# Q/K RMS normalisation: moving the inverse root from a two-step ScalarE sequence to a ScalarE Sqrt plus a VectorE reciprocal

A Trainium2 kernel in raw Bass, reviewed for correctness before it was run.

## The reference

~~~python
import jax, jax.numpy as jnp
from jax import lax
import numpy as np
D_MODEL = 1024
BATCH = 1
SEQ = 1024
DEPTH = 2
CHUNK = 64
BRANCH_WIDTH = D_MODEL // 2
N_BRANCHES = 4
HEAD_DIM = 64
N_Q_HEADS = BRANCH_WIDTH // HEAD_DIM
N_KV_HEADS = 2
Q_PER_KV = N_Q_HEADS // N_KV_HEADS
KV_WIDTH = N_KV_HEADS * HEAD_DIM
WINDOW = 128
WINDOW_CHUNKS = WINDOW // CHUNK
ROPE_THETA = 10000.0
POOL_WINDOWS = (2, 4, 8, 16)
N_POOL_GROUPS = len(POOL_WINDOWS)
POOL_GROUP = BRANCH_WIDTH // N_POOL_GROUPS
SGU_CHUNK = 128
N_SGU_GROUPS = 4
SGU_GROUP = BRANCH_WIDTH // N_SGU_GROUPS
CONV_WIDTH = 31
EPS = 1e-6
_SIZES = (
    BRANCH_WIDTH, KV_WIDTH, KV_WIDTH, BRANCH_WIDTH,
    BRANCH_WIDTH, BRANCH_WIDTH,
    BRANCH_WIDTH, BRANCH_WIDTH, BRANCH_WIDTH,
    BRANCH_WIDTH, BRANCH_WIDTH, BRANCH_WIDTH,
    N_BRANCHES * D_MODEL,
)
IN_WIDTH = int(sum(_SIZES))
SPLIT_POINTS = tuple(int(v) for v in np.cumsum(_SIZES)[:-1])
kernel_name = "hybrid_parallel_gated_streaming_block"
def rms_norm(x, g):
    xf = x.astype(jnp.float32)
    y = xf * lax.rsqrt(jnp.mean(xf * xf, axis=-1, keepdims=True) + EPS)
    return (y * g.astype(jnp.float32)).astype(x.dtype)
def layer_norm(x, g, b):
    xf = x.astype(jnp.float32)
    mu = jnp.mean(xf, axis=-1, keepdims=True)
    xc = xf - mu
    y = xc * lax.rsqrt(jnp.mean(xc * xc, axis=-1, keepdims=True) + EPS)
    return (y * g.astype(jnp.float32) + b.astype(jnp.float32)).astype(x.dtype)
def rope_tables(seq):
    pos = jnp.arange(seq, dtype=jnp.float32)
    inv = 1.0 / (ROPE_THETA ** (jnp.arange(0, HEAD_DIM, 2, dtype=jnp.float32) / HEAD_DIM))
    ang = pos[:, None] * inv[None, :]
    return jnp.cos(ang), jnp.sin(ang)
def apply_rope(x, cos, sin):
    xf = x.astype(jnp.float32)
    x1, x2 = jnp.split(xf, 2, axis=-1)
    c = cos[None, :, None, :]
    s = sin[None, :, None, :]
    return jnp.concatenate([x1 * c - x2 * s, x2 * c + x1 * s], axis=-1).astype(x.dtype)
def window_attention(q, k, v, sinks):
    B, S = q.shape[0], q.shape[1]
    nc = S // CHUNK
    qb = q.reshape(B, nc, CHUNK, N_KV_HEADS, Q_PER_KV, HEAD_DIM)
    pad = ((0, 0), ((WINDOW_CHUNKS - 1) * CHUNK, 0), (0, 0), (0, 0))
    kp = jnp.pad(k, pad).reshape(B, nc + WINDOW_CHUNKS - 1, CHUNK, N_KV_HEADS, HEAD_DIM)
    vp = jnp.pad(v, pad).reshape(B, nc + WINDOW_CHUNKS - 1, CHUNK, N_KV_HEADS, HEAD_DIM)
    kb = jnp.concatenate([kp[:, i:i + nc] for i in range(WINDOW_CHUNKS)], axis=2)
    vb = jnp.concatenate([vp[:, i:i + nc] for i in range(WINDOW_CHUNKS)], axis=2)
    scale = HEAD_DIM ** -0.5
    s = jnp.einsum('bcqhgd,bckhd->bchgqk', qb, kb,
                   preferred_element_type=jnp.float32) * scale
    key_chunk = (jnp.arange(nc)[:, None] - (WINDOW_CHUNKS - 1)
                 + (jnp.arange(WINDOW) // CHUNK)[None, :])
    valid = key_chunk >= 0
    s = jnp.where(valid[None, :, None, None, None, :], s, -jnp.inf)
    sink = sinks.astype(jnp.float32).reshape(N_KV_HEADS, Q_PER_KV)[None, None, :, :, None, None]
    m = jnp.maximum(jnp.max(s, axis=-1, keepdims=True), sink)
    p = jnp.exp(s - m)
    p = p / (jnp.sum(p, axis=-1, keepdims=True) + jnp.exp(sink - m))
    o = jnp.einsum('bchgqk,bckhd->bcqhgd', p.astype(vb.dtype), vb)
    return o.reshape(B, S, N_Q_HEADS * HEAD_DIM)
def multiscale_pool(p, w_mix, scale):
    B, S, C = p.shape
    pf = p.astype(jnp.float32)
    cs = jnp.cumsum(pf, axis=1)
    t = jnp.arange(1, S + 1, dtype=jnp.float32)
    outs = []
    for gi, w in enumerate(POOL_WINDOWS):
        lo, hi = gi * POOL_GROUP, (gi + 1) * POOL_GROUP
        c = cs[..., lo:hi]
        lag = jnp.pad(c, ((0, 0), (w, 0), (0, 0)))[:, :S]
        mean = (c - lag) / jnp.minimum(t, float(w))[None, :, None]
        outs.append(mean - pf[..., lo:hi])
    pooled = jnp.stack(outs, axis=2).astype(p.dtype)
    mixed = jnp.einsum('bsgc,gcd->bsgd', pooled, w_mix).reshape(B, S, C)
    return mixed * scale
def spatial_gating(u, v, ln_g, ln_b, w_s, b_s):
    B, S, C = u.shape
    v = layer_norm(v, ln_g, ln_b)
    n = S // SGU_CHUNK
    vb = v.reshape(B, n, SGU_CHUNK, N_SGU_GROUPS, SGU_GROUP)
    blk = jnp.arange(SGU_CHUNK) // CHUNK
    mask = blk[None, :] <= blk[:, None]
    w = jnp.where(mask[None], w_s, jnp.zeros_like(w_s))
    mixed = jnp.einsum('gij,bnjgc->bnigc', w, vb) + b_s.T[None, None, :, :, None]
    return u * mixed.reshape(B, S, C)
def conformer_conv(a, b, conv_w, conv_b, ln_g, ln_b):
    h = a * jax.nn.sigmoid(b)
    C = h.shape[-1]
    h = lax.conv_general_dilated(h, conv_w[:, None, :].astype(h.dtype), window_strides=(1,),
                                 padding=[(CONV_WIDTH - 1, 0)],
                                 dimension_numbers=('NWC', 'WIO', 'NWC'),
                                 feature_group_count=C) + conv_b
    h = layer_norm(h, ln_g, ln_b)
    return jax.nn.silu(h)
def hybrid_layer(x, cos, sin, norm_g, w_in, q_norm_g, k_norm_g, attn_sinks, pool_mix, pool_scale,
                 sgu_ln_g, sgu_ln_b, sgu_w, sgu_b, conv_w, conv_b, conv_ln_g, conv_ln_b,
                 w_branch, w_out):
    B, S, D = x.shape
    h = rms_norm(x, norm_g)
    proj = h @ w_in
    (q, k, v, z_a, p_in, z_b, u, v_sgu, z_c, glu_a, glu_b, z_d,
     merge) = jnp.split(proj, SPLIT_POINTS, axis=-1)
    q = apply_rope(rms_norm(q.reshape(B, S, N_Q_HEADS, HEAD_DIM), q_norm_g), cos, sin)
    k = apply_rope(rms_norm(k.reshape(B, S, N_KV_HEADS, HEAD_DIM), k_norm_g), cos, sin)
    v = v.reshape(B, S, N_KV_HEADS, HEAD_DIM)
    o_a = window_attention(q, k, v, attn_sinks)
    o_b = multiscale_pool(p_in, pool_mix, pool_scale)
    o_c = spatial_gating(u, v_sgu, sgu_ln_g, sgu_ln_b, sgu_w, sgu_b)
    o_d = conformer_conv(glu_a, glu_b, conv_w, conv_b, conv_ln_g, conv_ln_b)
    branches = jnp.stack([o_a * jax.nn.silu(z_a), o_b * jax.nn.silu(z_b),
                          o_c * jax.nn.silu(z_c), o_d * jax.nn.silu(z_d)], axis=2)
    branch_out = jnp.einsum('bsnw,nwd->bsnd', branches, w_branch)
    gates = jax.nn.sigmoid(merge.reshape(B, S, N_BRANCHES, D))
    mixed = jnp.sum(gates * branch_out, axis=2)
    return x + mixed @ w_out
def setup_inputs(seed: int = 0) -> dict:
    key = jax.random.key(seed)
    ks = jax.random.split(key, 20)
    f32 = jnp.float32
    nrm = lambda k, shape, s: jax.random.normal(k, shape, f32) * s
    L, W = DEPTH, BRANCH_WIDTH
    return {
        "x": nrm(ks[0], (BATCH, SEQ, D_MODEL), 1.0),
        "norm_g": 1.0 + nrm(ks[1], (L, D_MODEL), 0.05),
        "w_in": nrm(ks[2], (L, D_MODEL, IN_WIDTH), D_MODEL ** -0.5),
        "q_norm_g": 1.0 + nrm(ks[3], (L, HEAD_DIM), 0.05),
        "k_norm_g": 1.0 + nrm(ks[4], (L, HEAD_DIM), 0.05),
        "attn_sinks": nrm(ks[5], (L, N_Q_HEADS), 0.5),
        "pool_mix": nrm(ks[6], (L, N_POOL_GROUPS, POOL_GROUP, POOL_GROUP), POOL_GROUP ** -0.5),
        "pool_scale": 1.0 + nrm(ks[7], (L, W), 0.1),
        "sgu_ln_g": 1.0 + nrm(ks[8], (L, W), 0.05),
        "sgu_ln_b": nrm(ks[9], (L, W), 0.02),
        "sgu_w": nrm(ks[10], (L, N_SGU_GROUPS, SGU_CHUNK, SGU_CHUNK), SGU_CHUNK ** -0.5),
        "sgu_b": 1.0 + nrm(ks[11], (L, N_SGU_GROUPS, SGU_CHUNK), 0.1),
        "conv_w": nrm(ks[12], (L, CONV_WIDTH, W), CONV_WIDTH ** -0.5),
        "conv_b": nrm(ks[13], (L, W), 0.02),
        "conv_ln_g": 1.0 + nrm(ks[14], (L, W), 0.05),
        "conv_ln_b": nrm(ks[15], (L, W), 0.02),
        "w_branch": nrm(ks[16], (L, N_BRANCHES, W, D_MODEL), W ** -0.5),
        "w_out": nrm(ks[17], (L, D_MODEL, D_MODEL), D_MODEL ** -0.5),
    }
def reference(x, norm_g, w_in, q_norm_g, k_norm_g, attn_sinks, pool_mix, pool_scale,
              sgu_ln_g, sgu_ln_b, sgu_w, sgu_b, conv_w, conv_b, conv_ln_g, conv_ln_b,
              w_branch, w_out):
    cos, sin = rope_tables(x.shape[1])
    h = x
    for l in range(DEPTH):
        h = hybrid_layer(h, cos, sin, norm_g[l], w_in[l], q_norm_g[l], k_norm_g[l], attn_sinks[l],
                         pool_mix[l], pool_scale[l], sgu_ln_g[l], sgu_ln_b[l], sgu_w[l], sgu_b[l],
                         conv_w[l], conv_b[l], conv_ln_g[l], conv_ln_b[l], w_branch[l], w_out[l])
    return h
_drawn_inputs = setup_inputs
def setup_inputs(seed=0):
    import zlib
    import numpy as np
    out = dict(_drawn_inputs(seed))
    spreads = {}
    factors = {'q_norm_g': 8.0,
     'k_norm_g': 8.0,
     'attn_sinks': 8.0,
     'sgu_ln_g': 3.358,
     'sgu_ln_b': 7.84,
     'conv_b': 5.627,
     'conv_ln_g': 3.896,
     'conv_ln_b': 8.0}
    for name, (base, spread) in spreads.items():
        noise = np.random.default_rng([zlib.crc32(name.encode()), seed]).standard_normal(out[name].shape)
        drawn = base * np.exp(spread * noise) if base else spread * noise
        out[name] = __import__('jax').numpy.asarray(drawn.astype(out[name].dtype))
    for name, factor in factors.items():
        out[name] = (out[name] * factor).astype(out[name].dtype)
    return out
~~~

## The kernel before

This version passed the check below.

Parts that the change does not touch are left out, as marked.

~~~python
from contextlib import ExitStack
import concourse.bass as bass
from concourse import mybir
from concourse.alu_op_type import AluOpType as ALU
F32 = mybir.dt.float32
F32R = mybir.dt.float32r
ACT = mybir.ActivationFunctionType
AX = mybir.AxisListType
P = 128
LAYERS = 2
D = 1024
SEQ = 1024
W = 512
HD = 64
CHUNK = 64
NCHUNK = SEQ // CHUNK
KT = D // P
WT = W // P
TT = SEQ // P
HALF = 512
TAPS = 31
PADC = TAPS + 1
SW = PADC + SEQ
POOL_W = (2, 4, 8, 16)
POOL_PAD = 16
PW = POOL_PAD + SEQ
EPS = 1e-6
SCALE = HD ** -0.5
NEG = -1e30
UK = 4
UW = UK * P
RAWS = 6
SLOTS = 4
WARMUP = 18
C_G = 0
C_CW = C_G + KT
C_CB = C_CW + WT * TAPS
C_CLG = C_CB + WT
C_CLB = C_CLG + WT
C_PS = C_CLB + WT
C_SG = C_PS + WT
C_SB = C_SG + WT
C_SINK = C_SB + WT
C_QL = C_SINK + 8
C_QH = C_QL + 1
C_KA = C_QH + 1
C_KB = C_KA + 1
C_N = C_KB + 1
R_BS, R_N = 0, W
MAXS, NMAX, SDIFF, PSUM_, ESINK, DEN, RDEN = range(7)
PLAIN = (("VS", 8),)
STAGES = (("KV", 1), ("Q", 2), ("U", 2), ("ZC", 2), ("MC", 4), ("GLU", 4), ("ZA", 2), ("MA", 4), ("P", 2), ("ZB", 2), ("MB", 4),
          ("ZD", 2), ("MD", 4), ("O", 4))
MERGES = ("MC", "MA", "MB", "MD")
GATES = ("ZC", "ZA", "ZB", "ZD")
PROD = ("p1", "p6", "p5", "p7", "p2", "p3", "p4")
BLOCKS = ("B11", "B12", "B22", "B21")
BANK_OF = {"p1": "a", "p6": "b", "p5": "c", "p7": "d", "p2": "a", "p3": "c", "p4": "d",
           "B11": "b", "B12": "a", "B22": "c", "B21": "d"}
TAKEN_BEFORE = {"p1": 0, "p6": 0, "p5": 0, "p7": 0, "p2": 1, "p3": 1, "p4": 1,
                "B11": 1, "B12": 2, "B22": 2, "B21": 2}
TAKES = {"U": (2, 2, 2, 2), "GLU": (2, 1, 3, 3), "P": (2, 1, 2, 2), "KV": (2, 1, 2, 2), "Q": (2, 1, 2, 2), "O": (2, 2, 2, 2)}
TAKES.update({st: (3, 2, 3, 3) for st in MERGES}, **{st: (2, 2, 3, 3) for st in GATES})
SQUASHED = {"U": 0, "KV": 0, "Q": 0, "P": 0, "GLU": 1, "O": 0}
SQUASHED.update({st: 3 for st in MERGES}, **{st: 4 for st in GATES})
FIRST_OUT = ("w11", "w21", "w12", "w22")
FIRST_BANK = {(0, 0): "b", (0, 1): "a", (1, 0): "d", (1, 1): "c"}
# ... lines 68 to 114 left out
UNIT, FORM, STEP, LAST, FREED, BANK, BANK_N, SQ, SQ_N, SUM, SUM_N = schedule()
UNITS, FORMS, STEPS = len(UNIT), len(FORM), len(STEP)
CONV_GLU, CONV_ZA, CONV_MA, CONV_P, CONV_ZB = 10, 6, 16, 6, 2
def hybrid_block(nc, x, wstream, cols, rows, sgu_wt, pool_mix, rope, ident_in, edge_in, x_rows, out):
    ctx = ExitStack()
    with ctx:
        cursor = [(nc.sbuf_base + 31) // 32 * 32]
        def place(name, shape, dt, at=None):
            n = 4
            for v in shape[1:]:
# ... lines 125 to 130 left out
        def sem(name):
            return ctx.enter_context(nc.semaphore(name))
# ... lines 133 to 136 left out
        X_SLOT = {(0, 0): S_B11, (0, 1): S_F6, (1, 0): S_F7, (1, 1): S_B21}
        OPERAND = {"p1": S_B11, "p6": S_F6, "p5": S_F5, "p2": S_B21, "p7": S_F7, "p3": S_B22, "p4": S_F4}
# ... lines 139 to 147 left out
        XQ = {(0, 0): x11, (0, 1): x12, (1, 0): x21, (1, 1): x22}
# ... lines 149 to 217 left out
        nsink = place("nsink", [P, 8], F32)
        epst = place("epst", [P, 1], F32)
        ones_r = place("ones_r", [P, P], F32R)
        ones = ones_r[:].bitcast(F32)
        ident = place("ident", [P, P], F32)
        acc = ctx.enter_context(nc.psum_tensor("acc", [P, 2, SEQ], F32))
        aux = ctx.enter_context(nc.psum_tensor("aux", [P, 2, SEQ], F32))
        BANK_AP = dict(a=acc[:, 0, 0:HALF], b=acc[:, 0, HALF:SEQ], c=acc[:, 1, 0:HALF], d=acc[:, 1, HALF:SEQ])
        qd = nc.dram_tensor("qd", (P, WT, SEQ), F32).ap()
        rd = nc.dram_tensor("rd", (LAYERS, TT, P), F32).ap()
        od = nc.dram_tensor("od", (TT, P, W), F32).ap()
        md = nc.dram_tensor("md", (KT, 2, P, HALF), F32).ap()
# ... lines 230 to 268 left out
        h_scaled = sem("h_scaled")
        h_pooled = sem("h_pooled")
        g_scaled = sem("g_scaled")
        form_made = sem("form_made")
        f7_made = sem("f7_made")
        form_hi = sem("form_hi")
        form_ready = sem("form_ready")
        row_summed = sem("row_summed")
        bias_made = sem("bias_made")
        mix_high = sem("mix_high")
        mix_low = sem("mix_low")
        vs_taken = sem("vs_taken")
        sgu_var = sem("sgu_var")
        sgu_root = sem("sgu_root")
        vs_scales = sem("vs_scales")
        vs_ready = sem("vs_ready")
        sgu_mixed = sem("sgu_mixed")
        sgu_taken = sem("sgu_taken")
        swapped = sem("swapped")
        qk_squared = sem("qk_squared")
        qk_added = sem("qk_added")
        qk_high = sem("qk_high")
        qk_low = sem("qk_low")
        qk_summed = sem("qk_summed")
        qk_logged = sem("qk_logged")
        qk_root = sem("qk_root")
        v_copied = sem("v_copied")
        roped = sem("roped")
        turned = sem("turned")
        u_gated = sem("u_gated")
        gate_mul = sem("gate_mul")
        b_hi = sem("b_hi")
        gated = sem("gated")
        staged = sem("staged")
        scored = sem("scored")
        rowmax = sem("rowmax")
        probs_ready = sem("probs_ready")
        normed = sem("normed")
        p_turned = sem("p_turned")
        pt_ready = sem("pt_ready")
        pv_done = sem("pv_done")
        o_ready = sem("o_ready")
        fold_done = sem("fold_done")
        folded = sem("folded")
        conv_summed = sem("conv_summed")
        csum_high = sem("csum_high")
        csum_low = sem("csum_low")
        d_mean = sem("d_mean")
        d_centred = sem("d_centred")
# ... lines 318 to 326 left out
        ROWS_AT = ((), (0, 1, 2), (3, 4, 5), (6, 7), (), (), (), ())
        def x_turn(L, k, t):
            return 2 * KT * L + 2 * k + 1 - t
        X_DONE = [(0, 0), (0, 1), (1, 0), (1, 1)]
        for i in range(1, 4):
            X_DONE += [(2 * i + 1, 1), (2 * i, 0), (2 * i, 1), (2 * i + 1, 0)]
        X_BANK = {**FIRST_BANK, (3, 1): "b"}
# ... lines 334 to 342 left out
        def tile_bank(t):
            return (acc, aux)[t // 4][:, t % 4 // 2, t % 2 * HALF:(t % 2 + 1) * HALF]
        FORM_SRC = {"B11": (x11, S_B11), "B22": (x22, S_B22), "B21": (x21, S_B21), "F5": (x11, S_F5),
                    "F7": (x12, S_F7), "F6": (f6, S_F6), "F4": (f6, S_F4)}
        HIGHS = [(q, n) for q in ("B11", "F5", "F6", "F7", "B22", "B21", "F4") for n in range(2)]
        RESTS = [(q, n) for q in ("B11", "F6", "F5", "F7", "B21", "B22", "F4") for n in range(2)]
        MADE = [(q, n) for q in ("F5", "F6", "F4") for n in range(2)]
        NEEDS = {"p1": "B11", "p6": "F6", "p5": "F5", "p7": "F7", "p2": "B21", "p3": "B22", "p4": "F4"}
        QK_A = [kraw, qlo[0], qlo[1]]
        QK_B = [kt, qhi[0], qhi[1]]
        QK_AT = (("KV", 0), ("Q", 0), ("Q", 1))
# ... lines 354 to 376 left out
        FOLDED = ("w11", "w21", "w22", "w12")
# ... lines 378 to 385 left out
        PLACE = {"B11": (0, 0), "B12": (0, 1), "B22": (1, 1), "B21": (1, 0)}
        def mix_src(q, d):
            return {"B11": (d, 0), "B12": (d, 1), "B21": (d + 4, 0), "B22": (d + 4, 1), "F7": (d, 1)}[q]
        def mix_part(q, d):
            if q in ("F5", "F6", "F4"):
                return aux[:, d // 2, d % 2 * HALF:(d % 2 + 1) * HALF]
            return merged_block(*mix_src(q, d))
        MIX_SLOT = {"B11": S_B11, "B12": S_B12, "B21": S_B21, "B22": S_B22,
                    "F5": S_F5, "F7": S_F7, "F6": S_F6, "F4": S_F4}
        MIX_HI = [("B11", d) for d in range(4)] + [("F5", d) for d in range(4)]
# ... lines 396 to 398 left out
        MIX_REST = [("B11", d) for d in range(4)] + [("F5", 0), ("F5", 1), ("B21", 0), ("B21", 1)]
# ... lines 400 to 402 left out
        MIX_FORMS = [(q, d) for q in ("F5", "F7", "F6", "F4") for d in range(4)]
        MIX_COUNT = len(MIX_HI)
# ... lines 405 to 571 left out
        def _(pool):
# ... lines 573 to 610 left out
            for L in range(LAYERS):
# ... lines 612 to 618 left out
                for st, n in STAGES:
                    for i in range(n):
# ... lines 621 to 625 left out
                        first, second = wsum[:, 0, :], wsum[:, 1, :]
                        pool.wait_ge(lo_made, split(L, st, i, "p1") - 1)
                        add(first, w21, w22, sums_made)
                        w11 = loaded(L, st, i, "w11")
# ... lines 630 to 660 left out
        def _(pe):
            def three(dst, hi, lo, slot, kt0, first, last, cols=slice(0, HALF), resumed=False, half=None):
                for k in range(UK):
                    if half and k == UK // 2:
# ... lines 665 to 670 left out
                return mm
            def pair(L, st, i, between=None):
                between = between or {}
                for q in PROD + (blocks(st, i) if st in MERGES else ()):
# ... lines 675 to 685 left out
                    if (st, i) == ("O", 1) and q in ("p6", "p5", "p7", "p4"):
                        pe.wait_ge(mix_ready, mix_n(L, {"p6": "F6", "p5": "F5", "p7": "F7", "p4": "F4"}[q], 3))
                    pe.wait_ge(lo_made, split(L, st, i, name))
                    pe.wait_ge(taken[bank], bank_n(L, bank, (st, i), TAKEN_BEFORE[q]))
# ... lines 690 to 738 left out
            def sgu_mix(L, groups):
                if groups[0] == 0:
                    pe.wait_ge(vs_ready, 2 * TT * L + TT)
                    pe.wait_ge(bias_made, 2 * L + 2)
                    pe.wait_ge(qk_root, 3 * L + 1)
                else:
                    pe.wait_ge(vs_ready, 2 * TT * L + 2 * TT)
                    pe.wait_ge(v_copied, L + 1)
                    pe.wait_ge(qk_root, 3 * L + 2)
                for g in groups:
                    for n in range(TT):
# ... lines 750 to 770 left out
            def scores(L, m):
                pe.wait_ge(staged, L * TT + m + 1)
                pe.wait_ge(q_loaded[m % 2], 32 * (L * 4 + m // 2 + 1))
                if m == 0:
                    pe.wait_ge(qk_root, 3 * L + 3)
                    pe.wait_ge(sgu_taken, 4 * L + 4)
                else:
# ... lines 778 to 894 left out
        def _(act):
            def copy(dst, src):
                return nc.scalar.activation(dst, src, ACT.Copy)
            def high(f):
# ... lines 899 to 906 left out
                if name in ("p6", "p5", "p7", "p3"):
                    act.wait_ge(sums_made, sum_n(L, key[0], key[1], {"p5": 1, "p6": 2, "p7": 3, "p3": 4}[name]))
                    if name == "p7":
                        src = raw[:, (L * UNITS + UNIT[key[0], key[1], "w21"]) % RAWS, :]
# ... lines 911 to 923 left out
            FORM_KEY = {n: key for key, n in FORM.items()}
# ... lines 925 to 934 left out
            def rms_stage(L):
# ... lines 936 to 939 left out
                nc.scalar.activation(rms[:], acc[:, 1, HALF:HALF + TT] if L else rms[:], ACT.Sqrt, bias=epst[:],
                                     scale=1.0 / D).then_inc(rms_root, 1)
            def store_norms(L):
                act.wait_ge(norms_made, L + 1)
# ... lines 944 to 952 left out
            def x_rounded(L, k, t):
                nc.scalar.activation(fhi[X_SLOT[k // UK, t]][:, k % UK, :], x_block(k, t), ACT.Copy,
                                     scale=allp[:, L, C_G + k:C_G + k + 1]).then_inc(x_hi, 1)
            def take_vs(L, tile):
                src = (acc, aux)[tile // 4][:, tile % 4 // 2, :].rearrange("p (t g c) -> p t g c", t=2, g=WT)
# ... lines 958 to 960 left out
            def gain_scaled(L, half):
                for k in range(UK * half, UK * half + UK):
# ... lines 963 to 966 left out
                    nc.scalar.activation(x_block(k, t), x_block(k, t), ACT.Copy,
                                         scale=allp[:, L, C_G + k:C_G + k + 1]).then_inc(g_scaled, 1)
            def form_rounded(L, *qs_):
                for q in qs_:
                    src, slot = FORM_SRC[q]
                    for n in range(2):
# ... lines 973 to 985 left out
                        copy(fhi[slot][:, at, :], src[:, at, :]).then_inc(form_hi, 1)
            def begin_pair(L, st, i, after=None):
                act.wait_ge(step_done, stepped(L, st, i, "p1"))
                copy(xs_of(st, i), BANK_AP["a"]).then_inc(taken["a"], 1)
                for q in ("p1", "p6", "p5"):
# ... lines 991 to 1007 left out
            def branch_rounded(L, st, i, q, src):
# ... lines 1009 to 1011 left out
                else:
                    act.wait_ge(gate_mul, (L * 4 + GATES.index(st)) * 6 + 3 * i + ("C22", "C12", "C21").index(q) + 1)
                at = slice(t * HALF, (t + 1) * HALF)
                j = tile_of(st, i, r)
                product = src(j)[:, at] if q == "C11" else BANK_AP[{"C22": "b", "C12": "c", "C21": "d"}[q]]
                copy(bhi[:, j, at], product).then_inc(b_hi, 1)
            def take_folded(L, i, names):
                for q in names:
# ... lines 1020 to 1022 left out
                    at = (n - 1) % 2 * HALF
                    copy(raw[:, u % RAWS, :], aux[:, 0, at:at + HALF]).then_inc(folded, 1)
            def gate_pair(L, st, i, src, after=None):
                begin_pair(L, st, i, after)
                squash(L, st, i, "C22", ACT.Silu)
# ... lines 1028 to 1036 left out
                squash(L, st, i, "C12", ACT.Silu)
                next_high(L, st, i, "p3")
                branch_rounded(L, st, i, "C12", src)
                squash(L, st, i, "C21", ACT.Silu)
                next_high(L, st, i, "p4")
                branch_rounded(L, st, i, "C21", src)
            def merge_pair(L, st, i, after=None):
                after = after or {}
                begin_pair(L, st, i, after)
# ... lines 1046 to 1053 left out
                squash(L, st, i, "C12", ACT.Sigmoid)
                if "p3" in after:
                    after["p3"]()
                next_high(L, st, i, "p3")
                if "c21" in after:
                    after["c21"]()
# ... lines 1060 to 1073 left out
            def normal_vs(L, e, tiles):
                act.wait_ge(vs_scales, L + 1)
                for t in tiles:
                    nc.scalar.activation(vs[e][:, :, t, :], vs[e][:, :, t, :], ACT.Identity, bias=shift[:, t:t + 1],
                                         scale=rstd[:, 1, t:t + 1]).then_inc(vs_ready, 1)
            def square_a(L, n):
                st, i = QK_AT[n]
                act.wait_ge(taken["a"], bank_n(L, "a", (st, i), 2))
                act.wait_ge(taken["c"], bank_n(L, "c", (st, i), 2))
                if n == 2:
                    act.wait_ge(roped, 3 * L + 1)
                else:
                    act.wait_ge(form_ready, form_n(L, RESTS, "F4", 1))
                nc.scalar.activation(tmp[n][:], QK_A[n][:], ACT.Square).then_inc(qk_squared, 1)
            def square_b(L, n):
                st, i = QK_AT[n]
                if n:
                    act.wait_ge(taken["d"], bank_n(L, "d", (st, i), 2))
                    act.wait_ge(roped, 3 * L + n)
                else:
                    act.wait_ge(swapped, 16 * 4 * (L + 1))
                    act.wait_ge(row_summed, L + 1)
                nc.scalar.activation(sqs[:], QK_B[n][:], ACT.Square).then_inc(qk_squared, 1)
            def square_high(L, n):
                act.wait_ge(qk_added, 3 * L + n + 1)
                copy(sqh[:], tmp[n][:]).then_inc(qk_high, 1)
            def inverse_root(L, n):
                act.wait_ge(qk_summed, 3 * L + n + 1)
                nc.scalar.activation(sqs[:], aux[:, n % 2, :], ACT.Ln, bias=epst[:], scale=1.0 / HD
                                     ).then_inc(qk_logged, 1)
                act.wait_ge(qk_logged, 3 * L + n + 1)
                nc.scalar.activation(sqs[:], sqs[:], ACT.Exp, scale=-0.5).then_inc(qk_root, 1)
            def take_v(L):
                act.wait_ge(turned, L + 1)
                copy(vt[:].rearrange("p t c -> p (t c)"), aux[:, 0, :]).then_inc(v_copied, 1)
            def stage_keys(L, m):
                if m:
                    act.wait_ge(scored, L * TT + m)
                else:
                    act.wait_ge(roped, 3 * L + 1)
                    act.wait_ge(v_copied, L + 1)
                    act.wait_ge(qk_summed, 3 * L + 3)
                before = (2 * m - 1) % NCHUNK
                copy(ks[:, 0:CHUNK], kt[:, m * P:m * P + CHUNK])
                copy(ks[:, CHUNK:P], kt[:, before * CHUNK:(before + 1) * CHUNK])
                if m >= 2:
                    act.wait_ge(pv_done, L * TT + m - 1)
                copy(vst[0:CHUNK, m % 2, :], vt[0:CHUNK, m, :])
                copy(vst[CHUNK:P, m % 2, :], vt[CHUNK:P, (m - 1) % TT, :]).then_inc(staged, 1)
            def exps(L, m):
                act.wait_ge(rowmax, L * TT + m + 1)
                for n in range(8):
                    nc.scalar.activation(prob[:, n, :], aux[:, 0, n * P:(n + 1) * P], ACT.Exp,
                                         bias=st[:, NMAX, n:n + 1], scale=SCALE, accum_out=st[:, PSUM_, n:n + 1])
                nc.scalar.activation(st[:, ESINK, :], st[:, SDIFF, :], ACT.Exp).then_inc(probs_ready, 1)
                if m + 1 < TT:
                    stage_keys(L, m + 1)
            SLOT_LEFT = {"B11": "p1", "F5": "p5", "B12": "p4", "B21": "p2", "B22": "p3", "F7": "p7", "F6": "p6"}
# ... lines 1132 to 1145 left out
            act.wait_ge(consts_made, 1)
            nc.scalar.activation(nsink[:, 0:1], epst[:], ACT.Sqrt)
            high(0)
            act.wait_ge(cols_loaded, 16)
# ... lines 1150 to 1166 left out
            for L in range(LAYERS):
# ... lines 1168 to 1190 left out
                next_high(L, "VS", 7)
                take_vs(L, 4)
                take_vs(L, 6)
                form_rounded(L, "F7")
                form_rounded(L, "B22")
                def plain_pair(st, i, first=None, after=None):
                    begin_pair(L, st, i, after)
                    for q in ("p7", "p2", "p3", "p4"):
                        if q == "p2" and first:
                            act.wait_ge(step_done, stepped(L, st, i, "p2"))
                            first()
                        next_high(L, st, i, q)
                        if after and q in after:
                            after[q]()
                def first_of(dst):
                    return lambda: copy(dst[:, 0:HALF], BANK_AP["a"]).then_inc(taken["a"], 1)
                def sgu_scales():
                    act.wait_ge(sgu_var, L + 1)
                    nc.scalar.activation(rstd[:, 0, :], mv[:, :, 1], ACT.Sqrt, bias=epst[:]).then_inc(sgu_root, 1)
                plain_pair("KV", 0, first_of(kraw), {"p1": lambda: form_rounded(L, "B21"),
                                                     "p2": lambda: form_rounded(L, "F4")})
                plain_pair("Q", 0, first_of(qlo[0]), {
                    "p1": lambda: (square_a(L, 0), square_b(L, 0)), "p6": sgu_scales,
                    "p5": lambda: square_high(L, 0), "p2": lambda: normal_vs(L, 0, range(TT)),
                    "p3": lambda: inverse_root(L, 0)})
                plain_pair("Q", 1, first_of(qlo[1]), {
                    "p1": lambda: (square_a(L, 1), normal_vs(L, 1, range(4))),
                    "p6": lambda: (normal_vs(L, 1, range(4, TT)), square_b(L, 1)),
                    "p5": lambda: take_v(L), "p7": lambda: square_high(L, 1)})
                plain_pair("U", 0, None, {"p1": lambda: inverse_root(L, 1), "p6": lambda: square_a(L, 2)})
                plain_pair("U", 1, None, {"p1": lambda: square_b(L, 2), "p5": lambda: square_high(L, 2),
                                          "p3": lambda: inverse_root(L, 2)})
                gate_pair(L, "ZC", 0, branch_c)
                gate_pair(L, "ZC", 1, branch_c, {"p6": lambda L=L: stage_keys(L, 0)})
                for i in range(4):
                    merge_pair(L, "MC", i, {"p1": lambda L=L, i=i: exps(L, 2 * i),
                                            "c21": lambda L=L, i=i: exps(L, 2 * i + 1)})
                for i in range(4):
                    begin_pair(L, "GLU", i)
                    next_high(L, "GLU", i, "p7")
                    squash_first(L, "GLU", i, ACT.Sigmoid)
                    next_high(L, "GLU", i, "p2")
                    squash(L, "GLU", i, "C12", ACT.Sigmoid)
                    next_high(L, "GLU", i, "p3")
                    next_high(L, "GLU", i, "p4")
                for i in range(2):
                    gate_pair(L, "ZA", i, branch_c)
                for i in range(3):
                    merge_pair(L, "MA", i)
                merge_pair(L, "MA", 3, {"p3": lambda L=L: take_folded(L, 0, ("w11", "w21")),
                                        "C21": lambda L=L: take_folded(L, 0, ("w22", "w12"))})
                for i in range(2):
                    def first(i=i):
                        copy(pt[tile_of("P", i, 0)][:, POOL_PAD:POOL_PAD + HALF], BANK_AP["a"]).then_inc(taken["a"], 1)
                    plain_pair("P", i, first, None if i else {
                        "p5": lambda L=L: take_folded(L, 1, ("w11", "w21")),
                        "p7": lambda L=L: take_folded(L, 1, ("w22", "w12"))})
# ... lines 1248 to 1262 left out
                def normal_root():
                    act.wait_ge(d_var, L + 1)
                    nc.scalar.activation(conv[:, WT, PADC:SW], aux[:, 0, :], ACT.Sqrt, bias=epst[:],
                                         scale=1.0 / W).then_inc(d_root, 1)
                def swish(js):
                    for j in js:
                        act.wait_ge(d_normed, L * WT + j + 1)
                        nc.scalar.activation(conv[:, j, PADC:SW], conv[:, j, PADC:SW], ACT.Silu,
                                             bias=allp[:, L, C_CLB + j:C_CLB + j + 1],
                                             scale=allp[:, L, C_CLG + j:C_CLG + j + 1]).then_inc(d_act, 1)
                merge_pair(L, "MB", 0)
                merge_pair(L, "MB", 1, {"p2": lambda: sum_high(0)})
                merge_pair(L, "MB", 2, {"p1": lambda: squares((0, 1)), "p5": lambda: squares((2, 3)),
                                        "C21": lambda: sum_high(1)})
                merge_pair(L, "MB", 3, {"p1": normal_root, "bA": lambda: swish(range(4))})
                for i in range(2):
                    gate_pair(L, "ZD", i, branch_d)
                for i in range(3):
                    merge_pair(L, "MD", i)
                def mixes(*groups):
                    for q, ds in groups:
                        mix_rounded(L, q, ds)
                merge_pair(L, "MD", 3, {"p1": lambda: mixes(("B11", range(4))),
                                        "p7": lambda: mixes(("F5", range(4))),
                                        "p2": lambda: mixes(("B21", (0, 1))),
                                        "p3": lambda: mixes(("B22", (0, 1))),
                                        "C21": lambda: mixes(("B12", range(4))),
                                        "bA": lambda: mixes(("B21", (2, 3)), ("B22", (2,)))})
# ... lines 1291 to 1321 left out
                for i in range(1, 4):
                    begin_pair(L, "O", i, {"p1": lambda: square_x(0, 1), "p6": lambda: mixes(("F4", range(4))),
                                           "p5": lambda: square_x(2, 3)} if i == 1 else
                               {"p6": lambda i=i: next_rounded(i, "p6", (0, 1)),
                                "p5": lambda i=i: next_rounded(i, "p6", (2, 3))})
                    next_high(L, "O", i, "p7")
                    new_x(4 * i)
                    next_high(L, "O", i, "p2")
                    new_x(4 * i + 1)
                    next_rounded(i, "p2", (4,))
                    next_high(L, "O", i, "p3")
                    new_x(4 * i + 2)
                    next_rounded(i, "p2", (5,))
# ... lines 1335 to 1337 left out
            for t in range(2):
                act.wait_ge(x_stored[t], 16 * LAYERS * KT)
        @block.vector
        def _(dve):
            def mul(out, a, b):
                return nc.vector.tensor_tensor(out, a, b, ALU.mult)
            def add(out, a, b):
                return nc.vector.tensor_tensor(out, a, b, ALU.add)
            def sub(out, a, b):
                return nc.vector.tensor_tensor(out, a, b, ALU.subtract)
            def scaled(out, a, s, b, op):
                return nc.vector.scalar_tensor_tensor(out=out, in0=a, scalar=s, in1=b, op0=ALU.mult, op1=op)
            def square_added(n):
                half = X_DONE[n][1]
# ... lines 1352 to 1357 left out
            def norms(L):
                dve.wait_ge(rms_root, L + 1)
                nc.vector.reciprocal(rms[:], rms[:]).then_inc(norms_made, 1)
            def x_rest(L, k, t):
                dve.wait_ge(x_hi, x_turn(L, k, t) + 1)
# ... lines 1363 to 1368 left out
            def form(L, q):
                for n in range(2):
                    at = slice(2 * n, 2 * n + 2)
                    if q == "F5":
                        dve.wait_ge(h_pooled, 8 * L + 2 * (n + 1))
                        op = sub(x11[:, at, :], x11[:, at, :], x12[:, at, :])
                    elif q == "F6":
                        op = scaled(f6[:, at, :], x22[:, at, :], -1.0, x11[:, at, :], ALU.subtract)
                    else:
                        dve.wait_ge(h_pooled, 8 * L + 4 + 2 * (n + 1))
                        op = scaled(f6[:, at, :], f6[:, at, :], -1.0, x21[:, at, :], ALU.subtract)
                    op.then_inc(form_made, 1)
            def form_rest(L, q):
                src, slot = FORM_SRC[q]
                for n in range(2):
                    at = slice(2 * n, 2 * n + 2)
                    dve.wait_ge(form_hi, form_n(L, HIGHS, q, n))
                    sub(flo[slot][:, at, :], src[:, at, :], fhi[slot][:, at, :].bitcast(F32)).then_inc(form_ready, 1)
            def add_squares(L, n):
                dve.wait_ge(qk_squared, 6 * L + 2 * n + 2)
                add(tmp[n][:], tmp[n][:], sqs[:]).then_inc(qk_added, 1)
            def square_low(L, n):
                dve.wait_ge(qk_high, 3 * L + n + 1)
                sub(tmp_r[n][:], tmp[n][:], sqh[:].bitcast(F32)).then_inc(qk_low, 1)
            def rotate_k(L):
                dve.wait_ge(rope_loaded, 32 * (L + 1))
                dve.wait_ge(qk_root, 3 * L + 1)
                scaled(kraw[:], kraw[:], allp[:, L, C_KA:C_KA + 1], cost[:], ALU.mult)
                scaled(kt[:], kt[:], allp[:, L, C_KB:C_KB + 1], sint[:], ALU.mult)
                dve.drain()
                add(kt[:], kt[:], kraw[:])
                dve.drain()
                mul(kt[:], kt[:], sqs[:]).then_inc(roped, 1)
            def rotate_q(L, i):
                a_, b_, both = qlo[i], qhi[i], tmp[1 + i]
                def turn(t):
                    at = slice(t * HALF, (t + 1) * HALF)
                    if t == 0:
                        dve.wait_ge(qk_root, 3 * L + 2 + i)
                    dve.drain()
                    scaled(both[:, 0:HALF], a_[:, at], allp[:, L, C_QL:C_QL + 1], sint[:, at], ALU.mult)
                    scaled(both[:, HALF:SEQ], b_[:, at], allp[:, L, C_QH:C_QH + 1], sint[:, at], ALU.mult)
                    dve.drain()
                    scaled(a_[:, at], a_[:, at], allp[:, L, C_QL:C_QL + 1], cost[:, at], ALU.mult)
                    scaled(b_[:, at], b_[:, at], allp[:, L, C_QH:C_QH + 1], cost[:, at], ALU.mult)
                def join(t):
                    at = slice(t * HALF, (t + 1) * HALF)
                    dve.drain()
                    sub(a_[:, at], a_[:, at], both[:, HALF:SEQ])
                    add(b_[:, at], b_[:, at], both[:, 0:HALF])
                    dve.drain()
                    mul(a_[:, at], a_[:, at], sqs[:, at])
                    op = mul(b_[:, at], b_[:, at], sqs[:, at])
                    if t == 1:
                        op.then_inc(roped, 1)
                return lambda: turn(0), lambda: join(0), lambda: turn(1), lambda: join(1)
            def mix_taken(L, g):
                dve.wait_ge(sgu_mixed, 4 * L + g + 1)
                bias = rowb[:, R_BS + g * P:R_BS + (g + 1) * P].unsqueeze(1).to_broadcast([P, TT, P])
                scaled(oc[:, g, :].rearrange("p (n i) -> p n i", i=P),
                       aux[:, g % 2, :].rearrange("p (n i) -> p n i", i=P),
                       allp[:, L, C_SG + g:C_SG + g + 1], bias, ALU.add).then_inc(sgu_taken, 1)
            def sum_x(L, st, i):
                x_ = xs_of(st, i)
                dve.wait_ge(taken["a"], bank_n(L, "a", (st, i), 1))
                dve.wait_ge(step_done, stepped(L, st, i, "p6"))
                add(x_, x_, BANK_AP["b"]).then_inc(taken["b"], 1)
            def sum_v(L, st, i):
# ... lines 1437 to 1443 left out
            def sum_12(L, st, i, dst):
                dve.wait_ge(step_done, stepped(L, st, i, "p3"))
                dve.drain()
                return add(dst, v1[:], BANK_AP["c"])
# ... lines 1448 to 1452 left out
            def taps(L, n0, n1):
                for n in range(n0, min(n1, WT * TAPS)):
# ... lines 1455 to 1459 left out
                    if k == 0:
                        nc.vector.tensor_scalar(aux[:, 1, :], h, w, allp[:, L, C_CB + j:C_CB + j + 1], ALU.mult, ALU.add)
                    else:
                        o = convf[:, j * SW + PADC:(j + 1) * SW] if k == TAPS - 1 else aux[:, 1, :]
                        scaled(o, h, w, aux[:, 1, :], ALU.add)
            def gate(L, st, i, q, src):
                r, t = {"C11": (0, 0), "C22": (1, 1), "C12": (0, 1), "C21": (1, 0)}[q]
# ... lines 1467 to 1475 left out
            def gate_rest(L, st, i, q, src):
                n = ("C22", "C11", "C12", "C21").index(q)
                r, t = {"C11": (0, 0), "C22": (1, 1), "C12": (0, 1), "C21": (1, 0)}[q]
                at = slice(t * HALF, (t + 1) * HALF)
                dve.wait_ge(b_hi, gates_before(L, st) + 4 * i + n + 1)
                j = tile_of(st, i, r)
# ... lines 1482 to 1484 left out
                else:
                    bank = {"C22": "b", "C12": "c", "C21": "d"}[q]
                    sub(blo[:, j, at], BANK_AP[bank], bhi[:, j, at].bitcast(F32)).then_inc(taken[bank], 1)
            def gate_pair(L, st, i, src, tap0=0, tap_n=0, between=None):
                n = [tap0 + tap_n * e // 6 for e in range(7)]
                more = between or {}
# ... lines 1491 to 1584 left out
            def take_probs(L, m):
                dve.wait_ge(p_turned, L * TT + m + 1)
                nc.vector.tensor_copy(probt[:].rearrange("p n q -> p (n q)"), aux[:, 1, :]).then_inc(pt_ready, 1)
            def take_o(L, m):
                dve.wait_ge(pv_done, L * TT + m + 1)
# ... lines 1590 to 1614 left out
            nc.vector.memset(epst[:], EPS)
            nc.vector.memset(st[:], 0.0).then_inc(consts_made, 1)
            dve.wait_ge(cols_loaded, 16)
            for r in (0, 64):
# ... lines 1619 to 1626 left out
            for L in range(LAYERS):
# ... lines 1628 to 1641 left out
                dve.wait_ge(rows_loaded, 32 * (L + 1))
                nc.vector.memset(sgt[CHUNK:P, :, 0:CHUNK], 0.0).then_inc(bias_made, 1)
                dve.wait_ge(mix_high, L + 1)
                sub(srow[:, 1, :], sgt[:].rearrange("p g i -> p (g i)"),
# ... lines 1646 to 1836 left out
                def centre(j):
                    scaled(cv[j], aux[:, 0, :], -1.0 / W, cv[j], ALU.add).then_inc(d_centred, 1)
                def conv_sum(a, b, done=None):
                    dve.drain()
                    op = add(cv[WT], a, b)
# ... lines 1842 to 1861 left out
                merge_sums(L, "MB", 2, (rest_there, lambda: add_square(1), lambda: add_square(2),
                                        lambda: add_square(3), nothing, lambda: sum_low(1)) + (nothing,) * 2)
                def invert(e):
                    dve.wait_ge(d_root, L + 1)
                    at = slice(e * 256, (e + 1) * 256)
# ... lines 1867 to 1974 left out
def kernel(**inputs):
# ... lines 1976 to 1992 left out
    for l in range(LAYERS):
        w_in, w_br, w_out = a["w_in"][l], a["w_branch"][l], a["w_out"][l]
        def pair(cols_a, cols_b, wb=None, d=None, layout=units):
            ta, tb = layout(w_in[:, cols_a]), layout(w_in[:, cols_b])
            stream.append(np.stack([ta[0], tb[0], tb[1], ta[1]]))
# ... lines 1998 to 2033 left out
    for l in range(LAYERS):
# ... lines 2035 to 2039 left out
        cols.append(np.concatenate([tiles(a["norm_g"][l]), cwt, tiles(a["conv_b"][l]),
# ... lines 2041 to 2043 left out
                                    np.tile(a["q_norm_g"][l][:32], 4)[:, None],
                                    np.tile(a["q_norm_g"][l][32:], 4)[:, None],
                                    np.tile(a["k_norm_g"][l], 2)[:, None],
                                    np.tile(np.roll(a["k_norm_g"][l], 32), 2)[:, None]], axis=1))
# ... lines 2048 to 2055 left out
    rope = np.ascontiguousarray(np.stack([
        np.tile(t.astype(np.float32).T, (4, 1)) for t in (np.cos(ang), np.sin(ang))]))
# ... lines 2058 to 2064 left out
    args = [nc.dram_tensor(k, v.shape, mybir.dt.from_np(v.dtype), kind="ExternalInput").ap()
            for k, v in arrays.items()]
    res = nc.dram_tensor("out", (D, SEQ), F32, kind="ExternalOutput").ap()
# ... lines 2068 to 2071 left out
~~~

## The change

The inverse root for the q and k norms was a `Ln` followed by an `Exp` with scale -0.5 on ScalarE, joined by the semaphore `qk_logged`. The change computes `Sqrt` on ScalarE directly into `sqs` and lets VectorE take the reciprocal in place, in quarters of 256 columns, just before the rotation uses it. This drops one full-width activation per norm and one semaphore. It also keeps this part of ScalarE's stream on `Sqrt`, which the SGU scales already use, instead of `Ln` and `Exp`.

~~~diff
--- before.py
+++ after.py
@@ -289,9 +289,8 @@
         qk_added = sem("qk_added")
         qk_high = sem("qk_high")
         qk_low = sem("qk_low")
         qk_summed = sem("qk_summed")
-        qk_logged = sem("qk_logged")
         qk_root = sem("qk_root")
         v_copied = sem("v_copied")
         roped = sem("roped")
         turned = sem("turned")
@@ -1096,14 +1095,12 @@
                 nc.scalar.activation(sqs[:], QK_B[n][:], ACT.Square).then_inc(qk_squared, 1)
             def square_high(L, n):
                 act.wait_ge(qk_added, 3 * L + n + 1)
                 copy(sqh[:], tmp[n][:]).then_inc(qk_high, 1)
-            def inverse_root(L, n):
+            def mean_root(L, n):
                 act.wait_ge(qk_summed, 3 * L + n + 1)
-                nc.scalar.activation(sqs[:], aux[:, n % 2, :], ACT.Ln, bias=epst[:], scale=1.0 / HD
-                                     ).then_inc(qk_logged, 1)
-                act.wait_ge(qk_logged, 3 * L + n + 1)
-                nc.scalar.activation(sqs[:], sqs[:], ACT.Exp, scale=-0.5).then_inc(qk_root, 1)
+                nc.scalar.activation(sqs[:], aux[:, n % 2, :], ACT.Sqrt, bias=epst[:], scale=1.0 / HD
+                                     ).then_inc(qk_root, 1)
             def take_v(L):
                 act.wait_ge(turned, L + 1)
                 copy(vt[:].rearrange("p t c -> p (t c)"), aux[:, 0, :]).then_inc(v_copied, 1)
             def stage_keys(L, m):
@@ -1211,16 +1208,16 @@
                                                      "p2": lambda: form_rounded(L, "F4")})
                 plain_pair("Q", 0, first_of(qlo[0]), {
                     "p1": lambda: (square_a(L, 0), square_b(L, 0)), "p6": sgu_scales,
                     "p5": lambda: square_high(L, 0), "p2": lambda: normal_vs(L, 0, range(TT)),
-                    "p3": lambda: inverse_root(L, 0)})
+                    "p3": lambda: mean_root(L, 0)})
                 plain_pair("Q", 1, first_of(qlo[1]), {
                     "p1": lambda: (square_a(L, 1), normal_vs(L, 1, range(4))),
                     "p6": lambda: (normal_vs(L, 1, range(4, TT)), square_b(L, 1)),
                     "p5": lambda: take_v(L), "p7": lambda: square_high(L, 1)})
-                plain_pair("U", 0, None, {"p1": lambda: inverse_root(L, 1), "p6": lambda: square_a(L, 2)})
+                plain_pair("U", 0, None, {"p1": lambda: mean_root(L, 1), "p6": lambda: square_a(L, 2)})
                 plain_pair("U", 1, None, {"p1": lambda: square_b(L, 2), "p5": lambda: square_high(L, 2),
-                                          "p3": lambda: inverse_root(L, 2)})
+                                          "p3": lambda: mean_root(L, 2)})
                 gate_pair(L, "ZC", 0, branch_c)
                 gate_pair(L, "ZC", 1, branch_c, {"p6": lambda L=L: stage_keys(L, 0)})
                 for i in range(4):
                     merge_pair(L, "MC", i, {"p1": lambda L=L, i=i: exps(L, 2 * i),
@@ -1389,11 +1386,16 @@
                 add(tmp[n][:], tmp[n][:], sqs[:]).then_inc(qk_added, 1)
             def square_low(L, n):
                 dve.wait_ge(qk_high, 3 * L + n + 1)
                 sub(tmp_r[n][:], tmp[n][:], sqh[:].bitcast(F32)).then_inc(qk_low, 1)
+            def invert(e):
+                at = slice(e * 256, (e + 1) * 256)
+                nc.vector.reciprocal(sqs[:, at], sqs[:, at])
             def rotate_k(L):
                 dve.wait_ge(rope_loaded, 32 * (L + 1))
                 dve.wait_ge(qk_root, 3 * L + 1)
+                for e in range(4):
+                    invert(e)
                 scaled(kraw[:], kraw[:], allp[:, L, C_KA:C_KA + 1], cost[:], ALU.mult)
                 scaled(kt[:], kt[:], allp[:, L, C_KB:C_KB + 1], sint[:], ALU.mult)
                 dve.drain()
                 add(kt[:], kt[:], kraw[:])
@@ -1404,8 +1406,10 @@
                 def turn(t):
                     at = slice(t * HALF, (t + 1) * HALF)
                     if t == 0:
                         dve.wait_ge(qk_root, 3 * L + 2 + i)
+                    invert(2 * t)
+                    invert(2 * t + 1)
                     dve.drain()
                     scaled(both[:, 0:HALF], a_[:, at], allp[:, L, C_QL:C_QL + 1], sint[:, at], ALU.mult)
                     scaled(both[:, HALF:SEQ], b_[:, at], allp[:, L, C_QH:C_QH + 1], sint[:, at], ALU.mult)
                     dve.drain()
~~~

## The check

The check is the build for the chip, then a run in the instruction-level simulator with its race detector on. The run must end, and the outputs must be finite and agree with the reference within bounds. The ways it can end:

A. it passes
B. a data race: two accesses to the same memory (SBUF, PSUM or DRAM) that nothing orders, a PSUM bank conflict among them
C. a semaphore race: a wait that different increments can meet, or an increment or clear that is not ordered with a wait and can change what the wait sees
D. deadlock or hang: instructions wait on each other for ever, whether the build finds the cycle, the simulator stops, or the run times out
E. NaN or inf turns up in an output or on the way
F. wrong values: finite, but they differ from the reference by more than the check allows
G. a read of memory that was never written or still holds another tile's data, or an access out of bounds
H. the build refuses the kernel: no space, an operand or instruction that the hardware rules do not allow, or a check of the builder such as low-precision accumulation
I. the chip stops the program with an error

## The review, before the run

**Least trusted: the name `invert` on VectorE.**
- The change adds `def invert(e)` at the top level of `_(dve)`, beside `rotate_k`. The same function already has another `def invert(e):` inside `for L in range(LAYERS):`, next to `centre` and `conv_sum`. Its body begins `dve.wait_ge(d_root, L + 1)`.
- A Python `for` body opens no scope, so both definitions bind one local of `_`. `rotate_k` and `turn` hold `invert` as a free variable and look it up when called.
- Layer 0: the rotations run before the MB part executes the second `def`. They get the new helper, which is correct.
- The MB part of layer 0 then rebinds `invert` to the convolution helper, and nothing restores it.
- Layer 1: `rotate_k(1)` passes `dve.wait_ge(qk_root, 4)`, then calls `invert(0)`. This is now the convolution helper. Its `L` is the loop variable of `_`, now 1, so it emits `dve.wait_ge(d_root, 2)`.

**Who raises `d_root` to 2.**
- Only `normal_root` on ScalarE increments it, once per layer, from `merge_pair(L, "MB", 3, {"p1": normal_root, ...})`. The second increment is at the end of layer 1's MB stage.
- Before that, ScalarE must pass `square_b(1, 1)` in `Q` 1, which has `act.wait_ge(roped, 3 * L + n)`, so `roped >= 4`.
- The fourth `roped` is the last `mul` of `rotate_k(1)`, which sits behind the `d_root` wait in VectorE's in-order queue.
- VectorE waits for ScalarE's MB 3 and ScalarE waits for VectorE's `rotate_k`. PE also stops soon, since VectorE's `taken` increments cease. The cycle has no way out.
- If the wait could pass, the helper would still not invert `sqs`, and layer 1's q and k would be wrong. The stall comes first.

**`sqs` in layer 0, where the right helper runs.**
- ScalarE writes the root and increments `qk_root`. VectorE waits `3 * L + 1` for k and `3 * L + 2 + i` for q before any reciprocal. Ordered.
- `rotate_k`: four reciprocals cover columns 0 to 1023. Two `dve.drain()` stand between them and `mul(kt[:], kt[:], sqs[:])`. Safe.
- `rotate_q`: `turn(0)` inverts 0:512 and `turn(1)` inverts 512:1024. `join(t)` reads only its half, after drains. The `mul`s of `join(0)` touch 0:512 while `turn(1)` writes 512:1024, so they do not overlap.
- Next ScalarE write: `square_b(L, n)` for n of 1 or 2 waits for `roped`, which follows all inversions and multiplies. Safe.
- The earlier VectorE read in `add_squares` is ordered before the root through `qk_added`, `qk_high`, `qk_low` and `qk_summed`.

**PSUM and counts.**
- `qk_root` still rises three times per layer, now on the instruction that reads `aux[:, n % 2, :]`. PE's waits `3 * L + 1`, `+ 2` and `+ 3` before reusing `aux` still mean that the read is done.
- All visible uses of `qk_logged` were in the replaced helper and are removed.

**Rules and numerics.**
- In-place `nc.vector.reciprocal` on SBUF fp32 is already used on `rms`. `Sqrt` with `epst` as bias is already used too.
- `Sqrt(mean + EPS)` is positive, so the reciprocal is finite. `1/sqrt` equals the old `exp(-0.5 ln)`. No new accuracy or NaN concern.
- Dropping `Ln` for `Sqrt` changes only table switching.

Chances: A 3%, B 1%, C 1%, D 92%, E 0.5%, F 1.5%, G 0.5%, H 0.5%, I 0%.

Forecast: D.

## The result

The version deadlocked.

~~~text
DeadlockException: Deadlock detected!
simulate(): machine quiescent with 29 timeline(s) still parked — deadlock:
  core 0 I-16364: parked on SemWait { wait: SyncWait { sync_type: semaphore, id: 209, ant_name: Some("roped"), wait_mode: sem_ge_imm, wait_value: Some(4), wait_reg: None }, receive_overhead_ns: 8 }
  core 0 I-16366: parked on DeviceAcquire { device: Engine { engine: Activation, component: WAIT_STAGE }, role: OTHER, parts: DeviceParts { mask: 65535, mode: 0 } }
  core 0 I-20011: parked on SemWait { wait: SyncWait { sync_type: semaphore, id: 234, ant_name: Some("d_root"), wait_mode: sem_ge_imm, wait_value: Some(2), wait_reg: None }, receive_overhead_ns: 7 }
  core 0 I-20013: parked on DeviceAcquire { device: Engine { engine: DVE, component: WAIT_STAGE }, role: OTHER, parts: DeviceParts { mask: 65535, mode: 0 } }
  core 0 I-20015: parked on DeviceAcquire { device: Engine { engine: DVE, component: WAIT_STAGE }, role: OTHER, parts: DeviceParts { mask: 65535, mode: 0 } }
  core 0 I-20017: parked on DeviceAcquire { device: Engine { engine: DVE, component: WAIT_STAGE }, role: OTHER, parts: DeviceParts { mask: 65535, mode: 0 } }
  core 0 I-20018: parked on DeviceAcquire { device: Engine { engine: DVE, component: WAIT_STAGE }, role: OTHER, parts: DeviceParts { mask: 65535, mode: 0 } }
  core 0 I-20019: parked on DeviceAcquire { device: Engine { engine: DVE, component: WAIT_STAGE }, role: OTHER, parts: DeviceParts { mask: 65535, mode: 0 } }
  core 0 I-20020: parked on DeviceAcquire { device: Engine { engine: DVE, component: WAIT_STAGE }, role: OTHER, parts: DeviceParts { mask: 65535, mode: 0 } }
  core 0 I-2607: parked on SemWait { wait: SyncWait { sync_type: semaphore, id: 166, ant_name: Some("hi_made"), wait_mode: sem_ge_imm, wait_value: Some(339), wait_reg: None }, receive_overhead_ns: 35 }
  core 0 I-2610: parked on DeviceAcquire { device: Engine { engine: Pool, component: WAIT_STAGE }, role: OTHER, parts: DeviceParts { mask: 65535, mode: 0 } }
  core 0 I-798: parked on SemWait { wait: SyncWait { sync_type: semaphore, id: 167, ant_name: Some("lo_made"), wait_mode: sem_ge_imm, wait_value: Some(339), wait_reg: None }, receive_overhead_ns: 0 }
  core 0 I-9531: parked on DeviceAcquire { device: Engine { engine: PE, component: WAIT_STAGE }, role: OTHER, parts: DeviceParts { mask: 65535, mode: 0 } }
  core 0 I-9531: parked on SemWait { wait: SyncWait { sync_type: semaphore, id: 200, ant_name: Some("sgu_taken"), wait_mode: sem_ge_imm, wait_value: Some(5), wait_reg: None }, receive_overhead_ns: 29 }
[cut]
~~~

## The repair

A later version passed the same check. Against the failing version:

~~~diff
--- before.py
+++ after.py
@@ -1381,40 +1381,40 @@
                     at = slice(2 * n, 2 * n + 2)
                     dve.wait_ge(form_hi, form_n(L, HIGHS, q, n))
                     sub(flo[slot][:, at, :], src[:, at, :], fhi[slot][:, at, :].bitcast(F32)).then_inc(form_ready, 1)
             def add_squares(L, n):
                 dve.wait_ge(qk_squared, 6 * L + 2 * n + 2)
                 add(tmp[n][:], tmp[n][:], sqs[:]).then_inc(qk_added, 1)
             def square_low(L, n):
                 dve.wait_ge(qk_high, 3 * L + n + 1)
                 sub(tmp_r[n][:], tmp[n][:], sqh[:].bitcast(F32)).then_inc(qk_low, 1)
-            def invert(e):
+            def root_inverted(e):
                 at = slice(e * 256, (e + 1) * 256)
                 nc.vector.reciprocal(sqs[:, at], sqs[:, at])
             def rotate_k(L):
                 dve.wait_ge(rope_loaded, 32 * (L + 1))
                 dve.wait_ge(qk_root, 3 * L + 1)
                 for e in range(4):
-                    invert(e)
+                    root_inverted(e)
                 scaled(kraw[:], kraw[:], allp[:, L, C_KA:C_KA + 1], cost[:], ALU.mult)
                 scaled(kt[:], kt[:], allp[:, L, C_KB:C_KB + 1], sint[:], ALU.mult)
                 dve.drain()
                 add(kt[:], kt[:], kraw[:])
                 dve.drain()
                 mul(kt[:], kt[:], sqs[:]).then_inc(roped, 1)
             def rotate_q(L, i):
                 a_, b_, both = qlo[i], qhi[i], tmp[1 + i]
                 def turn(t):
                     at = slice(t * HALF, (t + 1) * HALF)
                     if t == 0:
                         dve.wait_ge(qk_root, 3 * L + 2 + i)
-                    invert(2 * t)
-                    invert(2 * t + 1)
+                    root_inverted(2 * t)
+                    root_inverted(2 * t + 1)
                     dve.drain()
                     scaled(both[:, 0:HALF], a_[:, at], allp[:, L, C_QL:C_QL + 1], sint[:, at], ALU.mult)
                     scaled(both[:, HALF:SEQ], b_[:, at], allp[:, L, C_QH:C_QH + 1], sint[:, at], ALU.mult)
                     dve.drain()
                     scaled(a_[:, at], a_[:, at], allp[:, L, C_QL:C_QL + 1], cost[:, at], ALU.mult)
                     scaled(b_[:, at], b_[:, at], allp[:, L, C_QH:C_QH + 1], cost[:, at], ALU.mult)
                 def join(t):
                     at = slice(t * HALF, (t + 1) * HALF)
                     dve.drain()
~~~

## Why

**The cause.** The change adds a helper `def invert(e):` in the body of VectorE's function `_(dve)`, beside `rotate_k`. Further down, inside that function's `for L in range(LAYERS):`, stands an older `def invert(e):` whose first line is `dve.wait_ge(d_root, L + 1)`. A `for` body opens no scope in Python, so the two definitions bind one local name. `rotate_k` and `turn` look that name up when they are called.

**Layer 0.** The rotations are traced before the second `def` is reached. They get the new helper and take the reciprocal of `sqs`. Three rotations bring `roped` to 3. The MB part then executes the older `def`, and nothing binds the name back.

**Layer 1, VectorE in code order.** `rotate_k(1)` emits `dve.wait_ge(qk_root, 3 * L + 1)`, which is 4. Its next call, `invert(0)`, is now the convolution helper. That helper's `L` is the loop variable, now 1, so it emits a wait for `d_root` at 2. The final `mul(kt[:], kt[:], sqs[:]).then_inc(roped, 1)`, the fourth `roped`, comes after that wait.

**Layer 1, ScalarE in code order.** In `plain_pair("Q", 1, ...)`, `square_b(L, 1)` emits `act.wait_ge(roped, 3 * L + n)`, which is 4. `normal_root`, the only printed incrementer of `d_root`, comes later, in `merge_pair(L, "MB", 3, {"p1": normal_root, ...})`. Layer 0 gave the first increment. Layer 1 would give the second.

**The cycle.** VectorE waits for a `d_root` increment that lies behind ScalarE's wait on `roped`. ScalarE waits for a `roped` increment that lies behind VectorE's wait on `d_root`. The tool prints both: `"roped"` parked with `wait_value: Some(4)`, and `"d_root"` parked with `wait_value: Some(2)`.

The MB part of layer 1 also emits `d_root` waits with value 2, but the parked one is not among them. With `roped` below 4, VectorE has not finished `rotate_k(1)`, which lies ahead of them.

**The other printed waits fit this.** `sgu_taken` at 5 is `4 * L + g + 1` for layer 1 and group 0, incremented by VectorE's `mix_taken`. `hi_made` and `lo_made` at 339 belong to the weight pipeline.

**The repair.** It renames the new helper to `root_inverted`, at its definition and at its three call lines: one in `rotate_k` and two in `turn`. Each rotation then reaches the reciprocal of `sqs` in both layers, and the older `invert` keeps its name for the convolution. No source line with a wait, an increment or arithmetic is altered, and this version passed. That cures the fault, and the rest of the change passed the check with it: the Sqrt on ScalarE, the reciprocals on VectorE and the removal of `qk_logged`. Every changed line of the repair is part of the rename.

**Not settled.** The line that emits PE's `sgu_taken` wait and the owners of the two weight-pipeline waits are left out. So is the rest of the older helper's body. The run therefore does not show what layer 1 would have computed without the wait.

## On a chip

It would hang there too, since the wrong wait is in VectorE's emitted instructions and its only printed incrementer lies behind ScalarE's own wait. This rests on the code and on the Trainium skill, page "PSUM — Partial Sum Buffer", which says that the ScalarE and VectorE queues are strict FIFO, so nothing behind either wait can run first; no chip run is shown.

## The review in hindsight

The review was right in letter and in cause. The deciding step was "A Python `for` body opens no scope, so both definitions bind one local of `_`", followed by asking which definition each layer's call would find. It then worked out `d_root` at 2 and `roped` at 4, and the tool printed both numbers. It also placed `square_b(1, 1)` ahead of `normal_root` on ScalarE before claiming a cycle.

Two details go beyond the evidence. "PE also stops soon, since VectorE's `taken` increments cease" names the wrong semaphore for the wait the run shows: one of the two entries for PE's I-9531 is a wait on `sgu_taken` at 5. VectorE increments that one as well, in `mix_taken`, so the conclusion stands. "If the wait could pass, the helper would still not invert `sqs`" relies on lines of the older helper that are left out. The semaphore's name makes it likely, but it was not checked, and nothing in the forecast depended on it.

Its safety argument for `sqs` in layer 0 is borne out for both layers by the repaired version, which passed with those waits and drains unchanged.

## What to carry to other kernels

When a change adds a nested helper to a long engine function, search the whole function for the same name, including `def`s inside its `for` loops, because they bind the same local. A helper called from an earlier closure is looked up at call time, so the first trip can be right while the second trip emits another helper's waits. Trace at least two trips of the layer loop. For any wait that seems out of place, find every incrementer and see whether it lies behind a wait on the stalled engine.
